# A change to a kernel

A Trainium2 kernel in Tile. Each change is traced through the code before it is run; then its result is given, and at the end why.

## The inputs

From the reference program:

~~~python
D_MODEL = 1024
BATCH = 1
SEQ = 256
DEPTH = 2
MEM_LEN = 256
DA_HEADS = 8
DA_HEAD_DIM = 64
DA_V_DIM = 2 * DA_HEAD_DIM
DA_WIDTH = DA_HEADS * DA_V_DIM
QK_WIDTH = DA_HEADS * 2 * DA_HEAD_DIM
LAMBDA_INIT_SCALE = 0.1
CONV_WIDTH = 512
CONV_K = 3
MEM_HEADS = 4
MEM_HEAD_DIM = 128
MEM_WIDTH = MEM_HEADS * MEM_HEAD_DIM
N_BRANCH = 3
ROPE_THETA = 10000.0
Q_BLOCK = 128
N_EXPERTS = 16
N_GROUPS = 4
EXPERTS_PER_GROUP = N_EXPERTS // N_GROUPS
TOP_K = 2
D_FF_EXPERT = 512
EXPERT_BLOCK = 128
LN_EPS = 1e-5
RMS_EPS = 1e-5
DEEPNORM_ALPHA = (2 * DEPTH) ** 0.25
DEEPNORM_BETA = (8 * DEPTH) ** -0.25
IN_SIZES = (QK_WIDTH, QK_WIDTH, DA_WIDTH, CONV_WIDTH, CONV_WIDTH, CONV_WIDTH, MEM_WIDTH, N_BRANCH * D_MODEL)
IN_COLS = sum(IN_SIZES)
IN_SPLITS = tuple(sum(IN_SIZES[:i + 1]) for i in range(len(IN_SIZES) - 1))
kernel_name = 'hybrid_diffattn_shortconv_memxattn_grouped_moe'
~~~

The reference program's inputs, by name, type and shape:

~~~text
x: float32 [1, 256, 1024]
mem: float32 [1, 256, 1024]
positions: int32 [1, 256]
w_in: float32 [2, 1024, 8192]
lambda_q1: float32 [2, 64]
lambda_k1: float32 [2, 64]
lambda_q2: float32 [2, 64]
lambda_k2: float32 [2, 64]
diff_subln_g: float32 [2, 128]
conv_w: float32 [2, 3, 512]
w_mem_kv: float32 [2, 1024, 1024]
w_br_attn: float32 [2, 1024, 1024]
w_br_conv: float32 [2, 512, 1024]
w_br_mem: float32 [2, 512, 1024]
w_out: float32 [2, 1024, 1024]
ln1_g: float32 [2, 1024]
ln1_b: float32 [2, 1024]
ln2_g: float32 [2, 1024]
ln2_b: float32 [2, 1024]
w_router: float32 [1024, 16]
router_bias: float32 [16]
w_exp_gate: float32 [2, 16, 1024, 512]
w_exp_up: float32 [2, 16, 1024, 512]
w_exp_down: float32 [2, 16, 512, 1024]
~~~

## The kernel

This version passes the check below. Parts that the changes do not touch are left out, as marked.

~~~python
import math
from contextlib import ExitStack, nullcontext
import numpy as np
import concourse.bass as bass
import concourse.tile as tile
from concourse import mybir
from concourse.bass import ds
from concourse._compat import with_exitstack
F32 = mybir.dt.float32
F32R = mybir.dt.float32r
BF = mybir.dt.bfloat16
I32 = mybir.dt.int32
AF = mybir.ActivationFunctionType
OP = mybir.AluOpType
AX = mybir.AxisListType
PE = mybir.EngineType.PE
D = 1024
S = 256
DEPTH = 2
H = 8
KD = D // 128
E = 16
EG = 4
CAP = 64
FF = 512
ALPHA = (2 * DEPTH) ** 0.25
EPS = 1e-5
NEG = -1.0e30
LAM = [0.8 - 0.6 * math.exp(-0.3 * l) for l in range(DEPTH)]
TWO_PI = 2.0 * math.pi
C1 = 6.28125
C2 = float(np.float32(math.floor((TWO_PI - C1) * 2 ** 20) / 2 ** 20))
C3 = float(np.float32(TWO_PI - C1 - C2))
MAGIC = 12582912.0
REV = (0, 0, 0, 0)
WARM = 0
EARLY = 0
NU = 5
GDVE = ()
BETWEEN = 3
AHEAD = 8
MORE = 3
STEADY = 9
HL_BUFS = 6
S_BUFS = 12
X_BUFS = 3
L_BUFS = 15
@with_exitstack
def trunk(ctx: ExitStack, tc: tile.TileContext, x, mem, positions, w_in, lq1, lk1, lq2, lk2, subln, conv_w,
          w_kv, w_ba, w_bc, w_bm, w_out, ln1_g, ln1_b, ln2_g, ln2_b, w_router, r_bias, w_eg, w_eu, w_ed,
          cst, out):
    nc = tc.nc
    const = ctx.enter_context(tc.tile_pool(name="const", bufs=1))
    sb = ctx.enter_context(tc.tile_pool(name="sb", bufs=1))
    ps = ctx.enter_context(tc.tile_pool(name="ps", bufs=1, space=bass.MemoryType.PSUM))
    ctx.enter_context(tc.manual_schedule(engines={PE}))
    def bank(shape, tag="g", dtype=F32):
        return ps.tile(shape, dtype, name="ps_" + tag, tag=tag, bufs=4)
    def big(shape, dtype, name):
        return sb.tile(shape, dtype, name=name, tag="L", bufs=L_BUFS)
    def small(shape, dtype, name):
        return sb.tile(shape, dtype, name=name, tag="S", bufs=S_BUFS)
    def other(shape, dtype, name):
        return sb.tile(shape, dtype, name=name, tag="X", bufs=X_BUFS)
    def row_bcast(src, n):
        return bass.AP(tensor=src.tensor, offset=src.offset, ap=[[0, 128], [1, n]])
    def ws(w, c0):
        return [((slice(0, 8),), w[:, c0:c0 + 256].rearrange("(k p) n -> p k n", p=128))], (8, 256)
    def mv(w, r0, c0):
        return [((slice(0, 4),), w[r0:r0 + 512, c0:c0 + 512].rearrange("(k p) n -> p k n", p=128))], (4, 512)
    def rows(w, r0):
        return [((slice(0, 2),), w[r0:r0 + 256, :].rearrange("(k p) n -> p k n", p=128))], (2, 1024)
    plan = []
    def plan_mem(l):
        plan.extend([ws(w_kv[l], 0), ws(w_kv[l], 256), mv(w_kv[l], 0, 512), mv(w_kv[l], 512, 512)])
    for l in range(DEPTH):
        wi = w_in[l]
        plan_mem(l)
        for p in range(4):
            plan += [ws(wi, p * 256), ws(wi, 1024 + p * 256)]
            if p % 2 == 0:
                c = 2048 + (p // 2) * 512
                plan += [mv(wi, 0, c), mv(wi, 512, c)]
        plan += [ws(wi, 4608), ws(wi, 4864)]
        for j in range(2):
            plan += [ws(wi, 4096 + j * 256), ws(wi, 3584 + j * 256), ws(wi, 3072 + j * 256)]
        for j in range(4):
            c = j * 256
            plan += [ws(wi, 5120 + i * 1024 + c) for i in range(3)]
            if 0 < j < 3:
                plan.append(rows(w_out[l], c - 256))
            plan.append(ws(w_ba[l], c))
            plan.append(([((slice(0, 4),), w_bc[l][:, c:c + 256].rearrange("(k p) n -> p k n", p=128)),
                          ((slice(4, 8),), w_bm[l][:, c:c + 256].rearrange("(k p) n -> p k n", p=128))],
                         (8, 256)))
        plan += [mv(w_eg[l][0], 0, 0)] if EARLY else []
        plan += [rows(w_out[l], 512), rows(w_out[l], 768)]
        plan += [] if EARLY else [mv(w_eg[l][0], 0, 0)]
        plan += [mv(w_eg[l][0], 512, 0)]
        for e in range(E):
            plan += [mv(w_eu[l][e], 0, 0), mv(w_eu[l][e], 512, 0)]
            if e + 1 < E:
                plan += [mv(w_eg[l][e + 1], 0, 0), mv(w_eg[l][e + 1], 512, 0)]
            plan += [mv(w_ed[l][e], 0, 0), mv(w_ed[l][e], 0, 512)]
    raws = {}
    state = {"fetched": 0, "taken": 0, "ahead": AHEAD}
    def fetch():
        i = state["fetched"]
        if i >= len(plan):
            return
        state["fetched"] = i + 1
        parts, (a, b) = plan[i]
        t = sb.tile([128, a, b], F32, name="raw", tag="L", bufs=L_BUFS)
        for (sl,), src in parts:
            nc.sync.dma_start(t[:, sl, :], src)
        raws[i] = t
    def ahead(n=None):
        if n is not None:
            state["ahead"] = n
        while state["fetched"] < min(len(plan), state["taken"] + state["ahead"]):
            fetch()
    def after(ins):
        return tc.issue_after(ins.ins) if ins is not None else nullcontext()
    def take(plain=False):
        i = state["taken"]
        state["taken"] = i + 1
        raw = raws.pop(i)
        a, b = plan[i][1]
        res = []
        for h in range(2):
            if (a, b) == (8, 256):
                src, shape = raw[:, :, h * 128:(h + 1) * 128], [128, 8, 128]
            else:
                src, shape = raw[:, h * (a // 2):(h + 1) * (a // 2), :], [128, a // 2, b]
                if plain and h:
                    res.append(src)
                    continue
            hi = sb.tile(shape, F32R, name="hi", tag="hi", bufs=HL_BUFS)
            lo = sb.tile(shape, F32R, name="lo", tag="lo", bufs=HL_BUFS)
            with after(state.get("act")):
                nc.scalar.activation(hi, src, AF.Copy)
            with after(state.get("dve")):
                nc.vector.tensor_tensor(lo, src, hi.bitcast(F32), op=OP.subtract)
            res.append((hi, lo))
        ahead()
        return res
    def split(hi, lo, src, scale=None):
        if scale is None:
            return (nc.scalar.activation(hi, src, AF.Copy),
                    nc.vector.tensor_tensor(lo, src, hi.bitcast(F32), op=OP.subtract))
        nc.scalar.activation(hi, src, AF.Copy, scale=scale)
        nc.vector.scalar_tensor_tensor(lo, src, scale, hi.bitcast(F32), op0=OP.mult, op1=OP.subtract)
    mm = nc.tensor.matmul
    def ws_block(dst, w, act, k0=0, n=8):
        (wh, wl), (ah, al) = w, act
        for k in range(n):
            mm(dst, wh[:, k0 + k, :], ah[:, k, :], start=(k == 0), stop=False)
            mm(dst, wh[:, k0 + k, :], al[:, k, :], start=False, stop=False)
        for k in range(n):
            mm(dst, wl[:, k0 + k, :], ah[:, k, :], start=False, stop=(k == n - 1))
    ones = const.tile([128, 128], F32, name="ones")
    jp = const.tile([128, 128], I32, name="jp")
    nc.gpsimd.iota(jp, pattern=[[1, 128]], base=0, channel_multiplier=-1)
    mts = {}
    def load_mem(l, eng):
        mt = big([128, 2, D], F32, "mt")
        for t in range(2):
            eng.dma_start(mt[:, t, :], mem[0, t * 128:(t + 1) * 128, :])
        mts[l] = mt
# ... lines 170 to 172 left out
    xt = big([128, 2, D], F32, "xt")
# ... lines 174 to 178 left out
    cc = const.tile([128, 2], F32, name="cc")
# ... lines 180 to 186 left out
        src = a if n > 1 else bass.AP(tensor=a.tensor, offset=a.offset, ap=[[128, 1], [1, 128]])
# ... lines 188 to 191 left out
    rb = const.tile([128, E], F32, name="rb")
    nc.gpsimd.dma_start(rb, row_bcast(r_bias, E))
    i64 = const.tile([128, CAP], F32, name="i64")
    nc.gpsimd.iota(i64, pattern=[[1, CAP]], base=1, channel_multiplier=0, allow_small_or_imprecise_dtypes=True)
    dec16 = const.tile([128, E], F32, name="dec16")
    nc.gpsimd.iota(dec16, pattern=[[-1, E]], base=E, channel_multiplier=0, allow_small_or_imprecise_dtypes=True)
    ident = const.tile([128, 128], F32, name="ident")
    nc.vector.tensor_scalar(ident, jp, 0.0, None, op0=OP.is_equal)
    identb = const.tile([128, 128], BF, name="identb")
    nc.vector.tensor_copy(identb, ident)
    before = const.tile([128, 128], BF, name="before")
    nc.vector.tensor_scalar(before, jp, 0.0, None, op0=OP.is_gt)
    cmask = const.tile([128, 128], F32, name="cmask")
    nc.vector.tensor_scalar(cmask, jp, 0.0, NEG, op0=OP.is_gt, op1=OP.mult)
    onesb = const.tile([128, 128], BF, name="onesb")
    nc.vector.memset(onesb, 1.0)
    nc.gpsimd.memset(ones, 1.0)
    mhalf = const.tile([128, 4], F32, name="mhalf")
    nc.gpsimd.memset(mhalf, -0.5)
    cmask2 = cmask[:, None, :].to_broadcast([128, 2, 128])
    def transposed(src):
        th, tl = big([128, KD, S], F32R, "th"), big([128, KD, S], F32R, "tl")
        for k in range(0, KD, 2):
            b = bank([128, 2, S])
            for a in range(2):
                for t in range(2):
                    nc.tensor.transpose(b[:, a, t * 128:(t + 1) * 128],
                                        src[:, t, (k + a) * 128:(k + a + 1) * 128], ident)
            state["last"] = split(th[:, k:k + 2, :], tl[:, k:k + 2, :], b)
        return th, tl
    def gain_shift(g, b):
        gb = big([128, 2, D], F32, "gb")
        nc.gpsimd.dma_start(gb[:, 0, :], row_bcast(g, D))
        nc.gpsimd.dma_start(gb[:, 1, :], row_bcast(b, D))
        return gb
    def rsqrt(v):
        nc.gpsimd.tensor_scalar(v, v, EPS, None, op0=OP.add)
        nc.gpsimd.tensor_tensor(v, v, mhalf[:, 0:1], op=OP.pow)
    def residual(xt, acc, st, t):
        sm = sb.tile([128, 2], F32, name="rsum", bufs=2)
        nm, rstd = st[:, 0, t:t + 1], st[:, 1, t:t + 1]
        for c in range(2):
            v = xt[:, t, c * 512:(c + 1) * 512]
            nc.vector.scalar_tensor_tensor(v, v, ALPHA, acc[c], op0=OP.mult, op1=OP.add, accum_out=sm[:, c:c + 1])
        nc.vector.tensor_scalar(nm, sm[:, 0:1], sm[:, 1:2], -1.0 / D, op0=OP.add, op1=OP.mult)
        sq = small([128, D], BF, "sqx")
        nc.scalar.activation(sq, xt[:, t, :], AF.Square, bias=nm, accum_out=rstd)
        nc.gpsimd.tensor_scalar(rstd, rstd, 1.0 / D, EPS, op0=OP.mult, op1=OP.add)
        nc.gpsimd.tensor_tensor(rstd, rstd, mhalf[:, 0:1], op=OP.pow)
    def normalise(xt, st, gb, t):
        v = xt[:, t, :]
        nc.vector.scalar_tensor_tensor(v, v, st[:, 0, t:t + 1], gb[:, 0, :], op0=OP.add, op1=OP.mult)
        nc.vector.scalar_tensor_tensor(v, v, st[:, 1, t:t + 1], gb[:, 1, :], op0=OP.mult, op1=OP.add)
    def layer_norm(xt, accs, gb):
        st = sb.tile([128, 2, 2, 6], F32, name="st")
        mvt = sb.tile([128, 2, 2], F32, name="mvt")
        for t in range(2):
            for c in range(2):
                v = xt[:, t, c * 512:(c + 1) * 512]
                nc.vector.scalar_tensor_tensor(v, v, ALPHA, accs[t][c], op0=OP.mult, op1=OP.add)
                nc.vector.bn_stats(st[:, t, c, :], v)
            nc.vector.bn_aggr(mvt[:, t, :], st[:, t])
            rsqrt(mvt[:, t, 1:2])
        for t in range(2):
            v = xt[:, t, :]
            nc.vector.scalar_tensor_tensor(v, v, mvt[:, t, 0:1], gb[:, 0, :], op0=OP.subtract, op1=OP.mult)
            nc.vector.scalar_tensor_tensor(v, v, mvt[:, t, 1:2], gb[:, 1, :], op0=OP.mult, op1=OP.add)
    kv = {}
    def mem_units(l):
        act = mT.pop(l)
        km = [small([128, 2, S], F32, "km") for _ in range(2)]
        vm = [small([128, 512], F32, "vm") for _ in range(2)]
        kv[l] = km, vm
        for j in range(2):
            b = bank([128, 2, S])
            w = take()
            for i in range(2):
                ws_block(b[:, i, :], w[i], act)
                yield 2600
            nc.scalar.activation(km[j], b, AF.Copy)
        yield from mv_units(act, vm)
    def mv_units(act, dsts):
# ... lines 274 to 289 left out
    mT = {0: transposed(mts.pop(0))}
    state["act"], state["dve"] = state["last"]
    units = mem_units(0)
    for _ in range(NU):
        next(units)
    state["act"] = state["dve"] = None
    xT = transposed(xt)
    for _ in units:
# ... lines 298 to 303 left out
    for name, quarter in (("sin", 0.0), ("cos", 0.25)):
# ... lines 305 to 319 left out
        tab = const.tile([128, S], F32, name=name)
# ... lines 321 to 328 left out
    def columns():
        b = bank([128, 62])
        nc.tensor.transpose(b, prow, ident[0:62, 0:62])
        pcol = const.tile([128, 62], F32, name="pcol")
        nc.vector.tensor_copy(pcol, b)
        lpr = const.tile([128, 2], F32, name="lpr")
# ... lines 335 to 338 left out
        for l in range(DEPTH):
            wg, wb = const.tile([128, KD, E], F32, name=f"wr{l}"), small([128, KD, E], F32, "wb")
# ... lines 341 to 345 left out
        par["subs"] = const.tile([128, DEPTH], F32, name="subs")
# ... lines 347 to 349 left out
    def sums(lpr, wbs):
        lexp = const.tile([128, 2, DEPTH], F32, name="lexp")
# ... lines 352 to 355 left out
        nlam = par["nlam"] = const.tile([128, DEPTH], F32, name="nlam")
# ... lines 357 to 360 left out
        mm(b, ones, wbs, start=True, stop=True)
        wsum = par["wsum"] = const.tile([128, DEPTH, E], F32, name="wsum")
        nc.scalar.activation(wsum, b[:, 0], AF.Copy)
        bw = par["bw"] = const.tile([128, DEPTH, E], F32, name="bw")
        nc.vector.tensor_tensor(bw, b[:, 1], rb[:, None, :].to_broadcast([128, DEPTH, E]), op=OP.add)
    def proj(l, xT, qk, vt, br, late2):
        def one():
            b = bank([128, 2, S])
            w = take()
            for i in range(2):
                ws_block(b[:, i, :], w[i], xT)
                yield 2600
            return b
# ... lines 374 to 413 left out
    def softmax_parts(b, width, scale, n=2):
        st = sb.tile([128, 3, 2], F32, name="smm", bufs=4)
        nc.vector.tensor_reduce(st[:, 0, :n], b, axis=AX.X, op=OP.max)
        nc.vector.tensor_scalar(st[:, 0, :n], st[:, 0, :n], -scale, None, op0=OP.mult)
        p = small([128, n, width], F32, "p")
        for c in range(n):
            nc.scalar.activation(p[:, c, :], b[:, c, :], AF.Exp, scale=scale, bias=st[:, 0, c:c + 1],
                                 accum_out=st[:, 1, c:c + 1])
        nc.vector.reciprocal(st[:, 2, :n], st[:, 1, :n])
        return p, st[:, 2, :]
    def attention(l, p, qk, vt, yT, fill, values):
# ... lines 425 to 427 left out
        for h in range(2):
            st = sb.tile([128, 3, 2, 2], F32, name="sm", bufs=4)
# ... lines 430 to 477 left out
        ss = sb.tile([128, 2, 2], F32, name="ss", bufs=2)
# ... lines 479 to 485 left out
        on = small([128, 2, 2, 128], F32, "on")
# ... lines 487 to 526 left out
    def mixers(l, xT, done):
# ... lines 528 to 530 left out
        def late():
            yT.extend([big([128, KD, S], F32R, "yh"), big([128, KD, S], F32R, "yl")])
        def late2():
            if "c" in br:
                return
            ch, cl = big([128, KD, S], F32R, "ch"), big([128, KD, S], F32R, "cl")
            br["c"] = ch[:, 0:4, :], cl[:, 0:4, :]
            br["m"] = ch[:, 4:8, :], cl[:, 4:8, :]
        gen = proj(l, xT, qk, vt, br, late2)
        def fill(ns):
            while ns > 0:
                try:
                    ns -= next(gen)
                except StopIteration:
                    return
        def values(i):
            while (i, "v") not in qk:
                next(gen)
# ... lines 549 to 563 left out
        for _ in gen:
            pass
        acc = None
        def out_proj(j):
            nonlocal acc
            if acc is None:
                acc = [[bank([128, 512], "acc") for _ in range(2)] for _ in range(2)]
            js = j if isinstance(j, tuple) else (j,)
            steps = []
            for j in js:
                w = take()
                m = ms[j]
                steps += [(j, i, a, ww) for i in range(2)
                          for a, ww in ((m[0], w[i][0]), (m[1], w[i][0]), (m[0], w[i][1]))]
            n = len(steps)
            for g in (range(2),) if len(js) == 1 else ((0,), (1,)):
                for s, (j, i, a, ww) in enumerate(steps):
                    for t in g:
                        for c in range(2):
                            mm(acc[t][c], a[:, i, t * 128:(t + 1) * 128], ww[:, 0, c * 512:(c + 1) * 512],
                               start=(j == 0 and s == 0), stop=(j == 3 and s == n - 1))
                    if len(js) > 1 and s == (n - 1, BETWEEN)[g[0]]:
                        done(g[0] and 2, acc)
                if len(js) > 1 and g[0]:
                    done(1, acc)
        ms = []
        for j in range(4):
# ... lines 591 to 603 left out
            for h in range(2):
                ws_block(prods[0][:, h, :], w[h], yT)
            w = take()
            for i, k0 in ((0, 0), (1, 4)):
                b = bank([128, 2, S])
                for h in range(2):
                    ws_block(b[:, h, :], w[h], br["c" if i == 0 else "m"], k0, 4)
                prods.append(b)
            for i in range(3):
                nc.vector.scalar_tensor_tensor(tg[i], tg[i], 1.0, prods[i], op0=OP.add, op1=OP.mult)
# ... lines 614 to 617 left out
            split(mh, ml, tg[0], 0.5)
            ms.append((mh, ml))
        ahead(AHEAD + MORE)
        first = [take()] if EARLY else []
        out_proj((2, 3))
        return first
        return acc
    def turn(xt, t, copies):
        rT = []
        for k in range(0, KD, 4):
            b = bank([128, 4, 128])
            for i in range(4):
                nc.tensor.transpose(b[:, i, :], xt[:, t, (k + i) * 128:(k + i + 1) * 128], ident)
            r = other([128, 4, 128], F32, "rT")
            if copies[k // 4]:
                nc.vector.tensor_copy(r, b)
            else:
                nc.scalar.activation(r, b, AF.Copy)
            rT.append(r)
        return rT
    def scores(l, rT, lt, t):
        b = bank([E, 128])
        for k in range(KD):
            mm(b, wr[l][:, k, :], rT[k // 4][:, k % 4, :], start=(k == 0), stop=(k == KD - 1))
        return nc.scalar.activation(lt[:, t * 128:(t + 1) * 128], b, AF.Copy)
    def route(l, lt, st):
        def rt(shape, name, dtype=F32):
            return sb.tile(shape, dtype, name=name)
# ... lines 646 to 656 left out
        T = range(2)
# ... lines 658 to 661 left out
        oh = [rt(sh, f"oh{i}") for i in range(2)]
        def first_of_max(src, i, dst):
            v.tensor_reduce(mx[:, i, :], src, axis=AX.X, op=OP.max)
            for t in T:
                v.scalar_tensor_tensor(key[:, t], src[:, t], col(i, t), dec16, op0=OP.is_equal, op1=OP.mult)
            v.tensor_reduce(mx[:, 2 + i, :], key, axis=AX.X, op=OP.max)
            for t in T:
                v.tensor_scalar(dst[:, t], key[:, t], col(2 + i, t), None, op0=OP.is_equal)
# ... lines 670 to 672 left out
        v.scalar_tensor_tensor(l2, oh[0], NEG, lg, op0=OP.mult, op1=OP.add)
        v.tensor_scalar(og, og, 1.0, -NEG, op0=OP.subtract, op1=OP.mult)
        v.tensor_tensor(l2.rearrange("p t (g e) -> p (t g) e", g=4), l2.rearrange("p t (g e) -> p (t g) e", g=4),
                        og.rearrange("p t g -> p (t g)")[:, :, None].to_broadcast([128, 8, 4]), op=OP.add)
        first_of_max(l2, 1, oh[1])
        v.tensor_add(asb, oh[0], oh[1])
        b = bank([128, 3, E])
        mm(b[:, 0, :], before, asb[:, 0, :], start=True, stop=True)
        mm(b[:, 1, :], onesb, asb[:, 0, :], start=True, stop=False)
        mm(b[:, 1, :], before, asb[:, 1, :], start=False, stop=True)
        mm(b[:, 2, :], onesb, asb[:, 0, :], start=True, stop=False)
        mm(b[:, 2, :], onesb, asb[:, 1, :], start=False, stop=True)
        slot = rt(sh, "slot")
        v.scalar_tensor_tensor(slot, b[:, 0:2, :], 1.0, asb, op0=OP.add, op1=OP.mult)
        yield slot
        cnti = rt([128, 1], "cnti", I32)
        v.tensor_reduce(cnti, b[:, 2, :], axis=AX.X, op=OP.max)
        g = nc.gpsimd
        w2, w1 = mx[:, 4, :], mx[:, 5, :]
        g.tensor_tensor(w2, mx[:, 1, :], mx[:, 0, :], op=OP.subtract)
        nc.scalar.activation(w2, w2, AF.Exp)
        g.tensor_scalar(w1, w2, 1.0, None, op0=OP.add)
        v.reciprocal(w1, w1)
        g.tensor_tensor(w2, w2, w1, op=OP.mult)
        gx, rem = rt(sh, "gx"), rt(sh, "rem")
        g.tensor_tensor(gw, oh[0], w1[:, :, None].to_broadcast(sh), op=OP.mult)
        g.tensor_tensor(rem, oh[1], w2[:, :, None].to_broadcast(sh), op=OP.mult)
        g.tensor_tensor(gw, gw, rem, op=OP.add)
        gp = rt([128, 2, E, 3], "gp", BF)
        g.tensor_copy(gp[:, :, :, 0], gw)
        g.tensor_tensor(rem, gw, gp[:, :, :, 0], op=OP.subtract)
        g.tensor_copy(gp[:, :, :, 1], rem)
        g.tensor_tensor(rem, rem, gp[:, :, :, 1], op=OP.subtract)
        g.tensor_copy(gp[:, :, :, 2], rem)
        g.tensor_scalar(gx, slot, CAP + 0.5, 1.0 / ALPHA, op0=OP.is_ge, op1=OP.mult)
        g.tensor_tensor(gx, gx, gw, op=OP.mult)
        yield gx, gp, cnti
    def overflow(l, xt, gx):
        xf = big([128, KD, S], F32, "xf")
        for k in range(0, KD, 2):
            b = bank([128, 2, S])
            for a in range(2):
                for t in range(2):
                    nc.tensor.transpose(b[:, a, t * 128:(t + 1) * 128],
                                        xt[:, t, (k + a) * 128:(k + a + 1) * 128], ident)
            nc.vector.tensor_copy(xf[:, k:k + 2, :], b)
        with tc.For_i(0, E, 1) as e:
            pr = []
            for w in (w_eg[l], w_eu[l]):
                b = [bank([128, FF]) for _ in range(2)]
                for k in range(KD):
                    wt = other([128, FF], F32, "wt")
                    nc.sync.dma_start(wt, w[ds(e, 1), k * 128:(k + 1) * 128, :].rearrange("o p n -> p (o n)"))
                    for t in range(2):
                        mm(b[t], xf[:, k, t * 128:(t + 1) * 128], wt, start=(k == 0), stop=(k == KD - 1))
                pr.append(b)
            hs = []
            for t in range(2):
                hx = other([128, FF], F32, "hx")
                nc.scalar.activation(hx, pr[0][t], AF.Silu)
                nc.vector.tensor_mul(hx, pr[1][t], hx)
                hs.append(hx)
            hT = big([128, 4, S], F32, "hTx")
            for t in range(2):
                b = bank([128, 4, 128])
                for f in range(4):
                    nc.tensor.transpose(b[:, f, :], hs[t][:, f * 128:(f + 1) * 128], ident)
                nc.vector.tensor_copy(hT[:, :, t * 128:(t + 1) * 128], b)
            for c in range(2):
                b = [bank([128, 512]) for _ in range(2)]
                for f in range(4):
                    wt = other([128, 512], F32, "wt")
                    nc.sync.dma_start(wt, w_ed[l][ds(e, 1), f * 128:(f + 1) * 128, c * 512:(c + 1) * 512]
                                      .rearrange("o p n -> p (o n)"))
                    for t in range(2):
                        mm(b[t], hT[:, f, t * 128:(t + 1) * 128], wt, start=(f == 0), stop=(f == 3))
                for t in range(2):
                    v = xt[:, t, c * 512:(c + 1) * 512]
                    nc.vector.scalar_tensor_tensor(v, b[t], gx[:, t, ds(e, 1)], v, op0=OP.mult, op1=OP.add)
    def warm(n):
        if n:
            b = bank([128, 4, 128])
            for _ in range(n):
                for i in range(4):
                    mm(b[:, i, :], identb, onesb, start=True, stop=True)
    def moe(l, xt, lt, st, gb, first):
        routing = route(l, lt, st)
        slot = next(routing)
        xh, xl = big([128, 2, D], F32R, "xh"), big([128, 2, D], F32R, "xl")
        for t in range(2):
            normalise(xt, st, gb, t)
            nc.scalar.activation(xh[:, t, :], xt[:, t, :], AF.Copy)
            nc.vector.tensor_tensor(xl[:, t, :], xt[:, t, :], xh[:, t, :].bitcast(F32), op=OP.subtract)
        PF, PD, XG, CT, GS = {}, {}, {}, {}, {}
        def places(g):
            pf = small([128, 2, EG, CAP], F32R, "pf")
            ins = nc.vector.tensor_tensor(pf, i64[:, None, None, :].to_broadcast([128, 2, EG, CAP]),
                                          slot[:, :, g * EG:(g + 1) * EG, None].to_broadcast([128, 2, EG, CAP]),
                                          op=OP.is_equal)
            if g == 0:
                state["dve"] = ins
            PF[g] = pf
        def gather(g):
            h = [big([128, 4, EG, 2 * CAP], F32R, f"xg{i}") for i in range(2)]
            h.append(small([128, 2, EG, CAP], F32, "xgf"))
            XG[g] = h
            pf = PF[g]
            for k in range(KD):
                yield
                b = bank([128, 2, EG, CAP])
                for i, xs in enumerate((xh, xl)):
                    full = k >= KD - 2
                    for t in range(2):
                        mm(b[:, 0 if full else i], xs[:, t, k * 128:(k + 1) * 128], pf[:, t],
                           start=(t == 0 and not (full and i)), stop=(t == 1 and not (full and not i)))
                if full:
                    src, dst = b[:, 0], h[2][:, k - KD + 2]
                else:
                    src, dst = b, h[k // 4][:, k % 4].rearrange("p e (h s) -> p h e s", h=2)
                if g == 0 and k in GDVE:
                    nc.vector.tensor_copy(dst, src)
                else:
                    nc.scalar.activation(dst, src, AF.Copy)
        def scatter_maps(g):
            pd = small([128, 2 * EG, 2, CAP], BF, "pd")
            nc.scalar.activation(pd, PF[g].bitcast(F32).rearrange("p t e s -> p (t e) s")[:, :, None, :]
                                 .to_broadcast([128, 2 * EG, 2, CAP]), AF.Copy)
            yield
            b = bank([128, EG, 4])
            for e in range(EG):
                for t in range(2):
                    mm(b[:, e, 0:3], pd[:, t * EG + e], gp[:, t, g * EG + e, :], start=(t == 0), stop=(t == 1))
            gs = sb.tile([128, EG], F32, name="gs", bufs=2)
            nc.vector.tensor_reduce(gs, b[:, :, 0:3], axis=AX.X, op=OP.add)
            GS[g] = gs
            CT[g] = [small([128, 2, S], F32R, "ct") for _ in range(2)]
            for e in range(0, EG, 2):
                yield
                b = bank([128, 2, S])
                for i in range(2):
                    for t in range(2):
                        mm(b[:, i, t * 128:(t + 1) * 128], pd[:, t * EG + e + i], identb, start=True, stop=True)
                nc.scalar.activation(CT[g][e // 2], b, AF.Copy)
        def group(g):
            places(g)
            yield from gather(g)
            yield from scatter_maps(g)
            yield
        state["ahead"] = STEADY
        prep = group(0)
        next(prep)
        gx, gp, cnti = next(routing)
        next(routing, None)
        for _ in range(KD):
            next(prep)
        acc = [[bank([128, 512], "acc") for _ in range(2)] for _ in range(2)]
        def up(e, mid=None):
            b = bank([128, FF])
            xg = XG[e // EG]
            w0 = first.pop() if first else take()
            w1 = take(plain=True)
            for n, w in enumerate((w0[0], w0[1], w1[0])):
                if n == 2:
                    for kk in range(2):
                        mm(b[0:CAP], xg[2][:, kk, e % EG, :], w1[1][:, kk, :], start=False, stop=False)
                    if mid is not None:
                        mid()
                for ww in w:
                    for kk in range(2):
                        mm(b, xg[n // 2][:, 2 * (n % 2) + kk, e % EG, :], ww[:, kk, :],
                           start=(n == 0 and kk == 0 and ww is w[0]), stop=(n == 2 and kk == 1 and ww is w[1]))
            r = small([CAP, FF], F32, "up")
            nc.scalar.activation(r, b[CAP:128], AF.Copy)
            nc.vector.tensor_tensor(r, b[0:CAP], r, op=OP.add)
            return r
        def hidden(gate):
            b = bank([128, 4, CAP])
            for f in range(4):
                nc.tensor.transpose(b[:, f, :], gate[:, f * 128:(f + 1) * 128], ident[0:CAP, 0:CAP])
            h = small([128, 4, 2 * CAP], F32R, "hT")
            split(h[:, :, 0:CAP], h[:, :, CAP:], b)
            return h
        def down(e, h):
            ys = []
            for c in range(2):
                b = bank([128, 512])
                w = take()
                for i in range(2):
                    for ww in w[i]:
                        for kk in range(2):
                            f = 2 * i + kk
                            mm(b, h[:, f, :], ww[:, kk, :], start=(f == 0 and ww is w[i][0]),
                               stop=(f == 3 and ww is w[i][1]))
                yh, yl = small([128, 512], F32R, "yh"), small([128, 512], F32R, "yl")
                split(yh, yl, b)
                ys.append((yh, yl))
            return ys
        def combine(e, ys):
            ct = CT[e // EG][e % EG // 2]
            for t in range(2):
                for c in range(2):
                    for i in range(2):
                        mm(acc[t][c], ct[:, e % 2, t * 128:(t + 1) * 128], ys[c][i],
                           start=(e == 0 and i == 0), stop=(e == E - 1 and i == 1))
        g_cur = up(0)
        state["act"] = state["dve"] = None
        for _ in prep:
            pass
        nc.scalar.activation(g_cur, g_cur, AF.Silu)
        pend = None
        for e in range(E):
            u = up(e)
            nc.vector.scalar_tensor_tensor(g_cur, u, GS[e // EG][0:CAP, e % EG:e % EG + 1], g_cur,
                                           op0=OP.mult, op1=OP.mult)
            hid, h = g_cur, []
            if e % EG == 0 and e // EG + 1 < E // EG:
                prep = group(e // EG + 1)
            if e % EG < 3:
                for _ in range(4):
                    next(prep, None)
            if e == E - 5:
                xt = big([128, 2, D], F32, "xt")
                for t in range(2):
                    nc.vector.tensor_tensor(xt[:, t, :], xl[:, t, :].bitcast(F32), xh[:, t, :].bitcast(F32),
                                            op=OP.add)
                most = nc.values_load(cnti[0:1, 0:1], min_val=0, max_val=S)
                with tc.If(most > CAP):
                    overflow(l, xt, gx)
            if e == E - 4 and l + 1 < DEPTH:
                load_mem(l + 1, nc.gpsimd)
            if e == E - 2 and l + 1 < DEPTH:
                mT[l + 1] = transposed(mts.pop(l + 1))
            if e + 1 < E:
                g_cur = up(e + 1, lambda: h.append(hidden(hid)))
                nc.scalar.activation(g_cur, g_cur, AF.Silu)
            else:
                h.append(hidden(hid))
            if pend is not None:
                combine(*pend)
            pend = e, down(e, h[0])
        combine(*pend)
        return xt, acc
    for l in range(DEPTH):
        gb, rT, st = [], [], sb.tile([128, 2, 2], F32, name="lnst", bufs=2)
        lt = small([E, S], F32, "lt")
        def done(t, acc):
            if t == 0:
                gb.append(gain_shift(ln1_g[l], ln1_b[l]))
            if t == 2:
                rT.append(turn(xt, 0, REV[0:2]))
                return
            residual(xt, acc[t], st, t)
            if t == 1:
                scores(l, rT[0], lt, 0)
                rT.append(turn(xt, 1, REV[2:4]))
                state["act"] = scores(l, rT[1], lt, 1)
        first = mixers(l, xT, done)
        xt, acc = moe(l, xt, lt, st, gb[0], first)
        layer_norm(xt, acc, gain_shift(ln2_g[l], ln2_b[l]))
        if l + 1 < DEPTH:
            units = mem_units(l + 1)
            ns = 0
            while ns < 10000:
                ns += next(units)
            xT = transposed(xt)
            for _ in units:
                pass
        else:
            for t in range(2):
                nc.sync.dma_start(out[0, t * 128:(t + 1) * 128, :], xt[:, t, :])
_INS = ['x', 'mem', 'positions', 'w_in', 'lambda_q1', 'lambda_k1', 'lambda_q2', 'lambda_k2', 'diff_subln_g',
        'conv_w', 'w_mem_kv', 'w_br_attn', 'w_br_conv', 'w_br_mem', 'w_out', 'ln1_g', 'ln1_b', 'ln2_g', 'ln2_b',
        'w_router', 'router_bias', 'w_exp_gate', 'w_exp_up', 'w_exp_down']
def _consts():
    inv = (10000.0 ** (-np.arange(0, 64, 2, dtype=np.float64) / 64)).astype(np.float32)
    sign = np.where((np.arange(128) // 32) % 2 == 0, -1.0, 1.0).astype(np.float32)
    return np.stack([np.tile(inv, 4), sign], axis=1)
def kernel(**inputs):
    import concourse.bacc as bacc
    from concourse.bass_utils import run_bass_kernel_spmd
    nc = bacc.Bacc("TRN2", target_bir_lowering=False, num_devices=1)
    arrays, args = {}, []
    for name in _INS:
        a = np.ascontiguousarray(inputs[name])
        arrays["in_" + name] = a
        args.append(nc.dram_tensor("in_" + name, a.shape, mybir.dt.from_np(a.dtype), kind="ExternalInput").ap())
    arrays["consts"] = _consts()
    args.append(nc.dram_tensor("consts", arrays["consts"].shape, F32, kind="ExternalInput").ap())
    args.append(nc.dram_tensor("out_0", (1, S, D), F32, kind="ExternalOutput").ap())
# ... lines 962 to 966 left out
~~~

## The check

Each version is built for the chip and then run in the instruction-level simulator with its race detector on. The run must end, and the outputs must be finite and agree with the reference within bounds. A version can fail by a data race, a semaphore race, a deadlock, NaN or inf, wrong values, a read of memory that it has not written, or a refusal by the build. The simulator fills memory that was never written with NaN and refuses most reads of bytes that still belong to an earlier tile. Tile gives a tile its slot at its first write; tiles of one tag take their slots in the order in which the code first writes them, while other ready work may be reordered; a deadlock over slots is found when the kernel is built.

## Change 1, to the kernel above

~~~diff
--- before.py
+++ after.py
@@ -32,11 +32,20 @@
 C2 = float(np.float32(math.floor((TWO_PI - C1) * 2 ** 20) / 2 ** 20))
 C3 = float(np.float32(TWO_PI - C1 - C2))
 MAGIC = 12582912.0
-REV = (0, 0, 0, 0)
-WARM = 0
-EARLY = 0
+REV = (0, 0, 0, 1)
+WARM = 20
+WARM2 = 0
+FILL = 20700
+MTE = 14
+IFE = 15
+MAN = None
+PU = 3
+PG = 3
+PH = 1
+PA = 1
+PC = 1
+PD = 1
 NU = 5
-GDVE = ()
 BETWEEN = 3
 AHEAD = 8
 MORE = 3
@@ -68,6 +77,8 @@
         return [((slice(0, 8),), w[:, c0:c0 + 256].rearrange("(k p) n -> p k n", p=128))], (8, 256)
     def mv(w, r0, c0):
         return [((slice(0, 4),), w[r0:r0 + 512, c0:c0 + 512].rearrange("(k p) n -> p k n", p=128))], (4, 512)
+    def part(w):
+        return [mv(w, 0, 0), mv(w, 512, 0) + (True,)]
     def rows(w, r0):
         return [((slice(0, 2),), w[r0:r0 + 256, :].rearrange("(k p) n -> p k n", p=128))], (2, 1024)
     plan = []
@@ -93,14 +104,13 @@
             plan.append(([((slice(0, 4),), w_bc[l][:, c:c + 256].rearrange("(k p) n -> p k n", p=128)),
                           ((slice(4, 8),), w_bm[l][:, c:c + 256].rearrange("(k p) n -> p k n", p=128))],
                          (8, 256)))
-        plan += [mv(w_eg[l][0], 0, 0)] if EARLY else []
         plan += [rows(w_out[l], 512), rows(w_out[l], 768)]
-        plan += [] if EARLY else [mv(w_eg[l][0], 0, 0)]
-        plan += [mv(w_eg[l][0], 512, 0)]
+        plan += part(w_eg[l][0])
         for e in range(E):
-            plan += [mv(w_eu[l][e], 0, 0), mv(w_eu[l][e], 512, 0)]
             if e + 1 < E:
-                plan += [mv(w_eg[l][e + 1], 0, 0), mv(w_eg[l][e + 1], 512, 0)]
+                plan += part(w_eu[l][e]) + part(w_eg[l][e + 1])
+            if e + 2 == E:
+                plan += part(w_eu[l][e + 1])
             plan += [mv(w_ed[l][e], 0, 0), mv(w_ed[l][e], 0, 512)]
     raws = {}
     state = {"fetched": 0, "taken": 0, "ahead": AHEAD}
@@ -109,7 +119,7 @@
         if i >= len(plan):
             return
         state["fetched"] = i + 1
-        parts, (a, b) = plan[i]
+        parts, (a, b) = plan[i][:2]
         t = sb.tile([128, a, b], F32, name="raw", tag="L", bufs=L_BUFS)
         for (sl,), src in parts:
             nc.sync.dma_start(t[:, sl, :], src)
@@ -121,29 +131,41 @@
             fetch()
     def after(ins):
         return tc.issue_after(ins.ins) if ins is not None else nullcontext()
-    def take(plain=False):
-        i = state["taken"]
-        state["taken"] = i + 1
-        raw = raws.pop(i)
-        a, b = plan[i][1]
-        res = []
-        for h in range(2):
-            if (a, b) == (8, 256):
-                src, shape = raw[:, :, h * 128:(h + 1) * 128], [128, 8, 128]
-            else:
-                src, shape = raw[:, h * (a // 2):(h + 1) * (a // 2), :], [128, a // 2, b]
-                if plain and h:
-                    res.append(src)
-                    continue
+    halves, ready = [], []
+    def pump(n=1):
+        while n > 0:
+            if not halves:
+                i = state["taken"]
+                if i == len(plan):
+                    return
+                state["taken"] = i + 1
+                raw = raws.pop(i)
+                a, b = plan[i][1]
+                for h in range(2):
+                    if (a, b) == (8, 256):
+                        halves.append((raw[:, :, h * 128:(h + 1) * 128], [128, 8, 128], False))
+                    else:
+                        halves.append((raw[:, h * (a // 2):(h + 1) * (a // 2), :], [128, a // 2, b],
+                                       h == 1 and len(plan[i]) > 2))
+            src, shape, _ = halves.pop(0)
             hi = sb.tile(shape, F32R, name="hi", tag="hi", bufs=HL_BUFS)
             lo = sb.tile(shape, F32R, name="lo", tag="lo", bufs=HL_BUFS)
             with after(state.get("act")):
                 nc.scalar.activation(hi, src, AF.Copy)
             with after(state.get("dve")):
                 nc.vector.tensor_tensor(lo, src, hi.bitcast(F32), op=OP.subtract)
-            res.append((hi, lo))
-        ahead()
-        return res
+            ready.append((hi, lo))
+            n -= 1
+            if halves and halves[0][2]:
+                ready.append(halves.pop()[0])
+            if not halves:
+                ahead()
+    def use():
+        if not ready:
+            pump()
+        return ready.pop(0)
+    def take():
+        return use(), use()
     def split(hi, lo, src, scale=None):
         if scale is None:
             return (nc.scalar.activation(hi, src, AF.Copy),
@@ -242,20 +264,25 @@
         v = xt[:, t, :]
         nc.vector.scalar_tensor_tensor(v, v, st[:, 0, t:t + 1], gb[:, 0, :], op0=OP.add, op1=OP.mult)
         nc.vector.scalar_tensor_tensor(v, v, st[:, 1, t:t + 1], gb[:, 1, :], op0=OP.mult, op1=OP.add)
-    def layer_norm(xt, accs, gb):
+    def layer_norm(xt, accs, gb, step=D, dst=None):
         st = sb.tile([128, 2, 2, 6], F32, name="st")
         mvt = sb.tile([128, 2, 2], F32, name="mvt")
-        for t in range(2):
-            for c in range(2):
+        for c in range(2):
+            for t in range(2):
                 v = xt[:, t, c * 512:(c + 1) * 512]
                 nc.vector.scalar_tensor_tensor(v, v, ALPHA, accs[t][c], op0=OP.mult, op1=OP.add)
                 nc.vector.bn_stats(st[:, t, c, :], v)
-            nc.vector.bn_aggr(mvt[:, t, :], st[:, t])
-            rsqrt(mvt[:, t, 1:2])
+                if c:
+                    nc.vector.bn_aggr(mvt[:, t, :], st[:, t])
+                    rsqrt(mvt[:, t, 1:2])
         for t in range(2):
-            v = xt[:, t, :]
-            nc.vector.scalar_tensor_tensor(v, v, mvt[:, t, 0:1], gb[:, 0, :], op0=OP.subtract, op1=OP.mult)
-            nc.vector.scalar_tensor_tensor(v, v, mvt[:, t, 1:2], gb[:, 1, :], op0=OP.mult, op1=OP.add)
+            for s0 in range(0, D, step):
+                s1 = s0 + step
+                v = xt[:, t, s0:s1]
+                nc.vector.scalar_tensor_tensor(v, v, mvt[:, t, 0:1], gb[:, 0, s0:s1], op0=OP.subtract, op1=OP.mult)
+                nc.vector.scalar_tensor_tensor(v, v, mvt[:, t, 1:2], gb[:, 1, s0:s1], op0=OP.mult, op1=OP.add)
+                if dst is not None:
+                    (nc.sync, nc.scalar)[s0 > 0].dma_start(dst[t * 128:(t + 1) * 128, s0:s1], v)
     kv = {}
     def mem_units(l):
         act = mT.pop(l)
@@ -618,9 +645,7 @@
             split(mh, ml, tg[0], 0.5)
             ms.append((mh, ml))
         ahead(AHEAD + MORE)
-        first = [take()] if EARLY else []
         out_proj((2, 3))
-        return first
         return acc
     def turn(xt, t, copies):
         rT = []
@@ -684,6 +709,7 @@
         mm(b[:, 2, :], onesb, asb[:, 1, :], start=False, stop=True)
         slot = rt(sh, "slot")
         v.scalar_tensor_tensor(slot, b[:, 0:2, :], 1.0, asb, op0=OP.add, op1=OP.mult)
+        warm(WARM2)
         yield slot
         cnti = rt([128, 1], "cnti", I32)
         v.tensor_reduce(cnti, b[:, 2, :], axis=AX.X, op=OP.max)
@@ -755,7 +781,7 @@
             for _ in range(n):
                 for i in range(4):
                     mm(b[:, i, :], identb, onesb, start=True, stop=True)
-    def moe(l, xt, lt, st, gb, first):
+    def moe(l, xt, lt, st, gb):
         routing = route(l, lt, st)
         slot = next(routing)
         xh, xl = big([128, 2, D], F32R, "xh"), big([128, 2, D], F32R, "xl")
@@ -763,7 +789,7 @@
             normalise(xt, st, gb, t)
             nc.scalar.activation(xh[:, t, :], xt[:, t, :], AF.Copy)
             nc.vector.tensor_tensor(xl[:, t, :], xt[:, t, :], xh[:, t, :].bitcast(F32), op=OP.subtract)
-        PF, PD, XG, CT, GS = {}, {}, {}, {}, {}
+        PF, XG, CT, GS = {}, {}, {}, {}
         def places(g):
             pf = small([128, 2, EG, CAP], F32R, "pf")
             ins = nc.vector.tensor_tensor(pf, i64[:, None, None, :].to_broadcast([128, 2, EG, CAP]),
@@ -789,10 +815,7 @@
                     src, dst = b[:, 0], h[2][:, k - KD + 2]
                 else:
                     src, dst = b, h[k // 4][:, k % 4].rearrange("p e (h s) -> p h e s", h=2)
-                if g == 0 and k in GDVE:
-                    nc.vector.tensor_copy(dst, src)
-                else:
-                    nc.scalar.activation(dst, src, AF.Copy)
+                nc.scalar.activation(dst, src, AF.Copy)
         def scatter_maps(g):
             pd = small([128, 2 * EG, 2, CAP], BF, "pd")
             nc.scalar.activation(pd, PF[g].bitcast(F32).rearrange("p t e s -> p (t e) s")[:, :, None, :]
@@ -826,25 +849,34 @@
         for _ in range(KD):
             next(prep)
         acc = [[bank([128, 512], "acc") for _ in range(2)] for _ in range(2)]
-        def up(e, mid=None):
+        def up(e, mids=None):
             b = bank([128, FF])
             xg = XG[e // EG]
-            w0 = first.pop() if first else take()
-            w1 = take(plain=True)
-            for n, w in enumerate((w0[0], w0[1], w1[0])):
-                if n == 2:
-                    for kk in range(2):
-                        mm(b[0:CAP], xg[2][:, kk, e % EG, :], w1[1][:, kk, :], start=False, stop=False)
-                    if mid is not None:
-                        mid()
+            def one(n, w):
                 for ww in w:
                     for kk in range(2):
                         mm(b, xg[n // 2][:, 2 * (n % 2) + kk, e % EG, :], ww[:, kk, :],
                            start=(n == 0 and kk == 0 and ww is w[0]), stop=(n == 2 and kk == 1 and ww is w[1]))
+            one(0, use())
+            one(1, use())
+            w, plain = use(), use()
+            for kk in range(2):
+                mm(b[0:CAP], xg[2][:, kk, e % EG, :], plain[:, kk, :], start=False, stop=False)
+            if mids:
+                mids()
+            one(2, w)
+            return b
+        def copied(b):
             r = small([CAP, FF], F32, "up")
             nc.scalar.activation(r, b[CAP:128], AF.Copy)
+            return r
+        def total(b, r):
             nc.vector.tensor_tensor(r, b[0:CAP], r, op=OP.add)
             return r
+        def gated(e, u, g):
+            nc.vector.scalar_tensor_tensor(g, u, GS[e // EG][0:CAP, e % EG:e % EG + 1], g,
+                                           op0=OP.mult, op1=OP.mult)
+            return g
         def hidden(gate):
             b = bank([128, 4, CAP])
             for f in range(4):
@@ -852,65 +884,86 @@
             h = small([128, 4, 2 * CAP], F32R, "hT")
             split(h[:, :, 0:CAP], h[:, :, CAP:], b)
             return h
-        def down(e, h):
+        def down(h, between):
             ys = []
             for c in range(2):
                 b = bank([128, 512])
-                w = take()
                 for i in range(2):
-                    for ww in w[i]:
+                    w = use()
+                    for ww in w:
                         for kk in range(2):
                             f = 2 * i + kk
-                            mm(b, h[:, f, :], ww[:, kk, :], start=(f == 0 and ww is w[i][0]),
-                               stop=(f == 3 and ww is w[i][1]))
+                            mm(b, h[:, f, :], ww[:, kk, :], start=(f == 0 and ww is w[0]),
+                               stop=(f == 3 and ww is w[1]))
                 yh, yl = small([128, 512], F32R, "yh"), small([128, 512], F32R, "yl")
                 split(yh, yl, b)
                 ys.append((yh, yl))
+                if c == 0:
+                    between()
             return ys
-        def combine(e, ys):
+        def combine(e, ys, cs=(0, 1)):
             ct = CT[e // EG][e % EG // 2]
             for t in range(2):
-                for c in range(2):
+                for c in cs:
                     for i in range(2):
                         mm(acc[t][c], ct[:, e % 2, t * 128:(t + 1) * 128], ys[c][i],
                            start=(e == 0 and i == 0), stop=(e == E - 1 and i == 1))
-        g_cur = up(0)
+        g = up(0)
+        g = total(g, copied(g))
         state["act"] = state["dve"] = None
         for _ in prep:
             pass
-        nc.scalar.activation(g_cur, g_cur, AF.Silu)
-        pend = None
-        for e in range(E):
-            u = up(e)
-            nc.vector.scalar_tensor_tensor(g_cur, u, GS[e // EG][0:CAP, e % EG:e % EG + 1], g_cur,
-                                           op0=OP.mult, op1=OP.mult)
-            hid, h = g_cur, []
-            if e % EG == 0 and e // EG + 1 < E // EG:
-                prep = group(e // EG + 1)
-            if e % EG < 3:
-                for _ in range(4):
-                    next(prep, None)
-            if e == E - 5:
-                xt = big([128, 2, D], F32, "xt")
-                for t in range(2):
-                    nc.vector.tensor_tensor(xt[:, t, :], xl[:, t, :].bitcast(F32), xh[:, t, :].bitcast(F32),
-                                            op=OP.add)
-                most = nc.values_load(cnti[0:1, 0:1], min_val=0, max_val=S)
-                with tc.If(most > CAP):
-                    overflow(l, xt, gx)
-            if e == E - 4 and l + 1 < DEPTH:
-                load_mem(l + 1, nc.gpsimd)
-            if e == E - 2 and l + 1 < DEPTH:
-                mT[l + 1] = transposed(mts.pop(l + 1))
-            if e + 1 < E:
-                g_cur = up(e + 1, lambda: h.append(hidden(hid)))
-                nc.scalar.activation(g_cur, g_cur, AF.Silu)
-            else:
-                h.append(hidden(hid))
-            if pend is not None:
-                combine(*pend)
-            pend = e, down(e, h[0])
-        combine(*pend)
+        nc.scalar.activation(g, g, AF.Silu)
+        pump(3)
+        ctx2 = tc.manual_schedule(engines=MAN) if MAN else nullcontext()
+        with ctx2:
+            pend, u = None, None
+            for e in range(E):
+                if e + 1 < E:
+                    u = up(e)
+                    pump(PU)
+                    u = total(u, copied(u))
+                h = gated(e, u, g)
+                if e % EG == 0 and e // EG + 1 < E // EG:
+                    prep = group(e // EG + 1)
+                if e % EG < 3:
+                    for _ in range(4):
+                        next(prep, None)
+                if e == E - 5:
+                    xt = big([128, 2, D], F32, "xt")
+                    for t in range(2):
+                        nc.vector.tensor_tensor(xt[:, t, :], xl[:, t, :].bitcast(F32), xh[:, t, :].bitcast(F32),
+                                                op=OP.add)
+                if e == E - 4 and l + 1 < DEPTH:
+                    load_mem(l + 1, nc.gpsimd)
+                if e == MTE and l + 1 < DEPTH:
+                    mT[l + 1] = transposed(mts.pop(l + 1))
+                hT = []
+                if e + 1 < E:
+                    def middle():
+                        pump(PG)
+                        hT.append(hidden(h))
+                        pump(PH)
+                    gb_ = up(e + 1, middle)
+                    r = copied(gb_)
+                    pump(PA)
+                    g = total(gb_, r)
+                    nc.scalar.activation(g, g, AF.Silu)
+                else:
+                    hT.append(hidden(h))
+                if pend is not None:
+                    combine(*pend)
+                if e + 2 == E:
+                    u = up(e + 1)
+                    u = total(u, copied(u))
+                pump(PC)
+                pend = e, down(hT[0], lambda: pump(PD))
+                if e == IFE:
+                    most = nc.values_load(cnti[0:1, 0:1], min_val=0, max_val=S)
+                    with tc.If(most > CAP):
+                        overflow(l, xt, gx)
+            for c in range(2):
+                combine(*pend, (c,))
         return xt, acc
     for l in range(DEPTH):
         gb, rT, st = [], [], sb.tile([128, 2, 2], F32, name="lnst", bufs=2)
@@ -926,20 +979,18 @@
                 scores(l, rT[0], lt, 0)
                 rT.append(turn(xt, 1, REV[2:4]))
                 state["act"] = scores(l, rT[1], lt, 1)
-        first = mixers(l, xT, done)
-        xt, acc = moe(l, xt, lt, st, gb[0], first)
-        layer_norm(xt, acc, gain_shift(ln2_g[l], ln2_b[l]))
-        if l + 1 < DEPTH:
+        mixers(l, xT, done)
+        xt, acc = moe(l, xt, lt, st, gb[0])
+        last = l + 1 == DEPTH
+        layer_norm(xt, acc, gain_shift(ln2_g[l], ln2_b[l]), *((512, out[0]) if last else ()))
+        if not last:
             units = mem_units(l + 1)
             ns = 0
-            while ns < 10000:
+            while ns < FILL:
                 ns += next(units)
             xT = transposed(xt)
             for _ in units:
                 pass
-        else:
-            for t in range(2):
-                nc.sync.dma_start(out[0, t * 128:(t + 1) * 128, :], xt[:, t, :])
 _INS = ['x', 'mem', 'positions', 'w_in', 'lambda_q1', 'lambda_k1', 'lambda_q2', 'lambda_k2', 'diff_subln_g',
         'conv_w', 'w_mem_kv', 'w_br_attn', 'w_br_conv', 'w_br_mem', 'w_out', 'ln1_g', 'ln1_b', 'ln2_g', 'ln2_b',
         'w_router', 'router_bias', 'w_exp_gate', 'w_exp_up', 'w_exp_down']
~~~

### Trace

1. The diff, in order:
   - Constants: `REV` ends in 1, `WARM` is 20, new `FILL`, `MTE`, `IFE`, `PU`..`PD`; `EARLY` and `GDVE` go.
   - `part` marks the second half of each gate or up matrix; the plan is reordered near the last expert.
   - `take` becomes `pump`/`use` over `halves` and `ready` (tags L, hi, lo).
   - `layer_norm` is reordered by column half, with an optional store from sync and scalar.
   - `mixers` loses `first`; `route` gains `warm(0)`; `gather` always copies on ScalarE.
   - `up`, `copied`, `total`, `gated`, `down` and `combine` are restructured (tags S, g, acc).
   - The expert loop pumps early, moves up(15) into e=14 and moves `overflow` to e=15.
   - The tail uses `FILL`.

2. Does plan order match use order? The plan is gate0; for e<14: up_e, gate_(e+1), down_e; for e=14: up_14, gate_15, up_15, down_14; then down_15. The code runs `up(0)`; each e<=14 calls `up(e)` then `up(e + 1, middle)`; e=14 calls `up(e + 1)` again before `down`. The two sequences are identical. At e=15, `gated(e, u, g)` takes u from that late call and g from the gate call.

3. Is `ready` aligned with what `use` expects? `part` yields three hi/lo pairs and then the raw: after the third pump, `halves[0][2]` is true and the raw is appended. `w, plain = use(), use()` takes exactly those.
   - Counting pairs: `pump(3)` leaves 3. `up(e)` leaves 0. PU gives gate's 3 plus plain. Gate takes all; the middle adds 3 and then 1 of down. PA and PC add h0 and h1 of the next up, making 6. `down` takes 4 and PD adds h2 with its plain, so 3 remain. The cycle closes.
   - e=14: the middle gives up_15's 3 plus plain and d0; PA gives d1; up(15) leaves 2; PC gives d2, PD gives d3; 0 remain.
   - e=15: PC d0, a pump in `use` d1, PD d2, a pump d3; 0 remain. In layer 1 this ends at `len(plan)` exactly, so no pop of an empty list occurs.

4. Do six hi/lo slots suffice? The worst point in code is 6 after PC. PD's seventh comes after the first two pairs of `down` have been read by matmuls already queued. In the middle the third gate pair is unread: 1 + 3 + 1 = 5, before `one(2, w)`. Neither exceeds 6. The raw DMA precedes every split, so no unwritten bytes are read.

5. Does tag L (15 slots) deadlock? A held `plain` raw now adds one to the 9 fetched ahead, whose reader is a later PE instruction.
   - e=9, h[1] of group 3: 9 raws, plain, xh, xl, XG[2] (2), h[0] make 15, and h[1] would be the 16th. Can one be freed without it? PE continues past k=4 and k=5, whose banks stay held. k=6 copies to `xgf` in tag S, and the fourth g bank serves `up(10)`, whose matmuls read plain and free it. Also down_9's first raw can be split early, since only 3 hi slots are in use and ScalarE and VectorE are not under `manual_schedule`. Either frees the slot, and later raws come after h[1] in tag order. The same holds at e=1 and e=5.
   - e=11, xt: XG[2] was last read by `up(11)`. 10 + xh, xl + XG[3] 2 + xt = 15. Fits.
   - e=14, `transposed`: 10 + xt + mt + XG[3] 2 = 14, th 15, tl 16. There are exactly four banks of transposes (k=0,2,4,6) and four g slots, so all reads of mt finish without tl. mt is released and tl takes it. up_15's first raw can be split early as well. No cycle.
   - e=15, overflow: 9 raws + xt + th, tl + xf + hTx = 14.

6. Tag S, 12 slots. The tightest is e=10 when `copied` writes the gate call's tile: four ys of 9, CT[2] 2, xgf 2, CT[3] 2, hT, the new tile = 12. At e=11, ys 4 + g + u + CT 4 + xgf 2 = 12. e=14 before and in `down`: CT 2, xgf, hT, g, u, ys 4 = 10 at most. All fit, and the oldest are released by work already emitted.

7. PSUM. `up` holds one g bank while `hidden` takes another; `copied` and `total` free the first. The four acc banks stay open across overflow, which uses only g banks, and its `pr` needs four: down(15)'s banks are drained by `split`. Each acc group still has its own bank, with start at e=0, i=0 and stop at e=15, i=1, so one group's start cannot clear another's bits (the Trainium skill's PSUM page gives the whole bank as the zero region). In `up`, the partial write to `b[0:CAP]` comes after the start matmul covered all 128 partitions, and the last pass closes the group.

8. Overflow moved. It reads xt (written at e=11), gx and cnti, single-buffer tiles not rewritten before the next layer's `route`. It writes xt before `layer_norm`. Its sum is additive, so the position changes nothing in value.

9. `layer_norm`: for c=0 both t, then c=1 with `bn_aggr` after both stats of that t exist. Normalisation halves are [0,512) and [512,1024) with matching gb slices; `out[0]` is [256,1024], so `dst` slices match. The scalar-queue store is an ordinary HWDGE DMA, whose wait Tile generates. `REV[3]=1` gives a VectorE fp32 PSUM-to-SBUF copy, legal.

10. `FILL = 20700`: could `next(units)` run out and raise StopIteration? The printed part yields 4 x 2600 = 10400; the rest is in `mv_units`, left out. Its values cannot be read. The `ws_block` cost of 24 matmuls of 256 columns against 48 of 512 would suggest a similar 10400, just above the threshold in total, but the printed lines do not settle it.

11. `warm(WARM)`'s call is in omitted lines. Its operands `identb` and `onesb` are written early and its bank is never read, so no unwritten data reaches a result. Removed names `EARLY` and `GDVE` have no printed remaining use.

12. Weighing: no printed line gives wrong order or uninitialised data. The riskiest access is the plain raw held across new L allocations; it closes by the mt release at e=14 and by `up(e + 1, middle)` reading plain with the fourth bank at e=9. The residual risks are slot deadlock under an unfavourable schedule and the unseen `mv_units` yields. The forecast is a pass.

Verdict before the run: it passes the check (chance of passing: 80 in 100).

### Result

The version passed the check.

## Why change 1 passed

A near version deadlocked:

~~~text
DeadlockException: Deadlock detected!
Tile xf_5862 (needed by I-5861, BassTileConditionalBlock from kernel.py::954) is waiting for a slot of tag 'L' of pool 'sb' (bufs=15); only 14 of that tag's slots are held (by mt_5615, raw_5637, raw_5655, raw_5681, raw_5700, raw_5738, raw_5744, raw_5769, raw_5787, raw_5813, raw_5832, xg0_5006, xg1_5007, xt_5480), but this control-flow block can't start until as many are free as its body uses.
If the tiles on a line above must be live at the same time, raise bufs= for their tag or give some of them another tag.
  line 1005, in kernel: with tile.TileContext(nc) as tc:
~~~

From that version to this one (the hunks that bear on the fault; 5 others are left out):

~~~diff
--- before.py
+++ after.py
@@ -33,8 +33,11 @@
 C3 = float(np.float32(TWO_PI - C1 - C2))
 MAGIC = 12582912.0
-REV = (0, 0, 0, 0)
-WARM = 0
-IFE = 13
-MAN = {PE, mybir.EngineType.DVE, mybir.EngineType.Activation}
+REV = (0, 0, 0, 1)
+WARM = 20
+WARM2 = 0
+FILL = 20700
+MTE = 14
+IFE = 15
+MAN = None
 PU = 3
 PG = 3
@@ -928,5 +937,5 @@
                 if e == E - 4 and l + 1 < DEPTH:
                     load_mem(l + 1, nc.gpsimd)
-                if e == E - 2 and l + 1 < DEPTH:
+                if e == MTE and l + 1 < DEPTH:
                     mT[l + 1] = transposed(mts.pop(l + 1))
                 hT = []
~~~

The place that bears on the fault is tag `L` (`bufs=15`) around `overflow`, whose body first writes `xf` and `hTx`.

The near version has `IFE = 13`. After `down` of expert 13, `pump(PD)` has emptied `halves`, so `ahead()` holds 9 fetched raws. The raw behind `plain` of `up(14)` is still unread. That gives 10 raws, plus `mt`, `xg0`, `xg1` and `xt`: the 14 in the message. One slot is free and two are needed. `mt` is read only by `transposed` at e = 14, and `xg0`/`xg1` by later `up` calls, all after the block, so nothing can release them. The deciding rule comes from the message: the block "can't start until as many are free as its body uses".

`IFE = 15` places the block after those readers. `mt` has been transposed at `e == MTE`, and group 3 of `XG` was last read by `up(15)` in trip 14. No `plain` is pending. The count is 9 raws + `xt` + `th` + `tl` = 12, and with the two it is 14 of 15. In the last layer there are no raws, `mt`, `th` or `tl`.

`MAN` differs too: in the near version it also orders ScalarE and VectorE, so the splits written after the block, which read the fetched raws, cannot run ahead of it and free a slot (`IFE` alone was not run).

On a chip. No chip run of this version is shown, and a pass in the simulator leaves that open.

The trace in hindsight. The forecast was right. Step 5 decided it: its sum for e = 15, "9 raws + xt + th, tl + xf + hTx = 14", recounts correctly and covers the place where the near version broke. It did not state that a control-flow block needs its slots free together, and step 12 ranked the held `plain` raw first instead. One number in step 6 is too high: at e = 11 `CT[2][0]` was last read by `combine` of expert 9 in trip 10, so at most 3 `CT` tiles are held, not 4, and the sum is at most 11; the conclusion that tag S fits is unchanged. Step 10 rested on left-out lines of `mv_units` and a guess at its yields; the pass settles that `next(units)` does not run out before 20700. Step 11 rested on the unseen call of `warm`, which the pass also settles for the simulator. The e = 9 and e = 14 slot doubts are settled for the build.

To carry over. When a `tc.If` block that allocates pool tiles is moved, count at its new position every tile of that tag whose last reader has to run after the block (for example by data, or because its engine is under `manual_schedule`), including a raw kept alive by an unsplit half that such a reader takes, and require room for all the body's slots at once.
